# A change to a kernel

A Trainium2 kernel in Tile. Each change is traced through the code before it is run; then its result is given, and at the end why.

## The inputs

From the reference program:

~~~python
D_MODEL = 2048
BATCH = 1
SEQ = 256
DEPTH = 1
D_MIX = D_MODEL
A_HEADS = 4
A_HEAD_DIM = 128
A_VDIM = 2 * A_HEAD_DIM
A_WIDTH = A_HEADS * A_VDIM
Q_BLOCK = 128
M_HEADS = 4
M_QK_DIM = 128
M_VDIM = 256
M_WIDTH = M_HEADS * M_VDIM
M_CHUNK = 128
CONV_K = 4
GATE_CAP = 15.0
D_FF = 256 * ((8 * D_MODEL // 3 + 255) // 256)
EPS = 1e-6
SPLIT_SIZES = [
    A_HEADS * 2 * A_HEAD_DIM,
    A_HEADS * 2 * A_HEAD_DIM,
    A_WIDTH,
    M_HEADS * M_QK_DIM,
    M_HEADS * M_QK_DIM,
    M_WIDTH,
    M_WIDTH,
    M_HEADS,
    M_HEADS,
]
N_IN = sum(SPLIT_SIZES)
kernel_name = 'hymba_style_diffattn_mlstm_macaron'
_drawn_inputs = setup_inputs
def setup_inputs(seed: int = 0) -> dict:
    key = jax.random.key(seed)
    ks = jax.random.split(key, 24)
    f32 = jnp.float32
    def nrm(k, shape, scale):
        return jax.random.normal(k, shape, f32) * scale
    def gain(k, shape):
        return 1.0 + 0.02 * jax.random.normal(k, shape, f32)
    f_bias = jnp.linspace(3.0, 6.0, M_HEADS, dtype=f32)[None, :] + nrm(ks[13], (DEPTH, M_HEADS), 0.1)
    return {
        'x': nrm(ks[0], (BATCH, SEQ, D_MODEL), 1.0),
        'ffn1_norm': gain(ks[1], (DEPTH, D_MODEL)),
        'ffn1_w_gate': nrm(ks[2], (DEPTH, D_MODEL, D_FF), D_MODEL ** -0.5),
        'ffn1_w_up': nrm(ks[3], (DEPTH, D_MODEL, D_FF), D_MODEL ** -0.5),
        'ffn1_w_down': nrm(ks[4], (DEPTH, D_FF, D_MODEL), D_FF ** -0.5),
        'mix_norm': gain(ks[5], (DEPTH, D_MODEL)),
        'w_in': nrm(ks[6], (DEPTH, D_MODEL, N_IN), D_MODEL ** -0.5),
        'lam_q1': nrm(ks[7], (DEPTH, A_HEAD_DIM), 0.1),
        'lam_k1': nrm(ks[8], (DEPTH, A_HEAD_DIM), 0.1),
        'lam_q2': nrm(ks[9], (DEPTH, A_HEAD_DIM), 0.1),
        'lam_k2': nrm(ks[10], (DEPTH, A_HEAD_DIM), 0.1),
        'attn_head_norm': gain(ks[11], (DEPTH, A_HEADS, A_VDIM)),
        'conv_w': nrm(ks[12], (DEPTH, CONV_K, 1, 2 * M_HEADS * M_QK_DIM), CONV_K ** -0.5),
        'conv_b': nrm(ks[14], (DEPTH, 2 * M_HEADS * M_QK_DIM), 0.01),
        'b_igate': nrm(ks[15], (DEPTH, M_HEADS), 0.1),
        'b_fgate': f_bias,
        'mlstm_head_norm': gain(ks[16], (DEPTH, M_HEADS, M_VDIM)),
        'w_out': nrm(ks[17], (DEPTH, D_MIX, D_MODEL), D_MIX ** -0.5),
        'ffn2_norm': gain(ks[18], (DEPTH, D_MODEL)),
        'ffn2_w_gate': nrm(ks[19], (DEPTH, D_MODEL, D_FF), D_MODEL ** -0.5),
        'ffn2_w_up': nrm(ks[20], (DEPTH, D_MODEL, D_FF), D_MODEL ** -0.5),
        'ffn2_w_down': nrm(ks[21], (DEPTH, D_FF, D_MODEL), D_FF ** -0.5),
        'final_norm': gain(ks[22], (D_MODEL,)),
    }
def setup_inputs(seed=0):
    import zlib
    import numpy as np
    out = dict(_drawn_inputs(seed))
    spreads = {}
    factors = {'ffn1_norm': 5.133,
     'mix_norm': 2.869,
     'lam_k1': 3.802,
     'lam_q2': 3.709,
     'attn_head_norm': 142.518,
     'conv_b': 64.0,
     'b_igate': 200.0,
     'mlstm_head_norm': 188.994,
     'ffn2_norm': 28.343,
     'final_norm': 22.564}
    for name, (base, spread) in spreads.items():
        noise = np.random.default_rng([zlib.crc32(name.encode()), seed]).standard_normal(out[name].shape)
        drawn = base * np.exp(spread * noise) if base else spread * noise
        out[name] = __import__('jax').numpy.asarray(drawn.astype(out[name].dtype))
    for name, factor in factors.items():
        out[name] = (out[name] * factor).astype(out[name].dtype)
    return out
~~~

## The kernel

This version passes the check below. Parts that the changes do not touch are left out, as marked.

~~~python
import functools
import math
from contextlib import ExitStack
import concourse.bass as bass
import concourse.tile as tile
from concourse import mybir
from concourse._compat import with_exitstack
F32 = mybir.dt.float32
F32R = mybir.dt.float32r
BF16 = mybir.dt.bfloat16
AF = mybir.ActivationFunctionType
ALU = mybir.AluOpType
AX = mybir.AxisListType
PSUM = bass.MemoryType.PSUM
P = 128
D = 2048
S = 256
NT = S // P
KD = D // P
F = 5632
KF = F // P
CW = 512
NH = 4
DK = 128
VD = 256
EPS = 1e-6
CAP = 15.0
LAM_INIT = 0.8 - 0.6 * math.exp(0.0)
NEG = -1.0e30
UK = 2
NP = 4
PARTS = (4, 4, 3)
LK = 4
AHEAD = 400
XLATE = 75
WARM = 10
FLUSH = 3
G_FFN1, G_MIX, G_FFN2, G_CW, G_CB, G_ATT, G_ML = 0, 16, 32, 48, 80, 88, 96
N_PAR = 104
@with_exitstack
def tile_trunk_layer(ctx: ExitStack, tc: tile.TileContext, x, xt, par, bias_if, lamv, fnorm,
                     wg1, wu1, wd1, wqk0, wqk1, wqk2, win, wout, wg2, wu2, wd2, out):
    nc = tc.nc
    const = ctx.enter_context(tc.tile_pool(name="const", bufs=1))
    big = ctx.enter_context(tc.tile_pool(name="big", bufs=1))
    slots = ctx.enter_context(tc.tile_pool(name="slots", bufs=22))
    work = ctx.enter_context(tc.tile_pool(name="work", bufs=8))
    wr = ctx.enter_context(tc.tile_pool(name="wr", bufs=4))
    wrp = ctx.enter_context(tc.tile_pool(name="wrp", bufs=3))
    wsp = ctx.enter_context(tc.tile_pool(name="wsp", bufs=4))
    small = ctx.enter_context(tc.tile_pool(name="small", bufs=2))
    ps_acc = ctx.enter_context(tc.tile_pool(name="ps_acc", bufs=6, space=PSUM))
    ps_tr = ctx.enter_context(tc.tile_pool(name="ps_tr", bufs=2, space=PSUM))
    wqk = [wqk0, wqk1, wqk2]
    uid = [0]
    def nm(s):
        uid[0] += 1
        return f"{s}_{uid[0]}"
    prm = const.tile([P, N_PAR], F32, name="prm")
    nc.scalar.dma_start(prm, par)
    zeros = work.tile([P, CW], BF16, tag="w", name="zeros")
    nc.vector.memset(zeros, 0.0)
    touch = const.tile([1, 2], F32, name="touch")
    nc.vector.memset(touch, 0.0)
    nc.scalar.copy(touch[:, 0:1], touch[:, 1:2])
    warm = ps_tr.tile([P, CW], F32, tag="tr", name="warm")
    for _ in range(WARM):
        nc.tensor.matmul(warm, zeros[:, 0:P], zeros, start=True, stop=True)
    ident = const.tile([P, P], F32, name="ident")
    nc.gpsimd.memset(ident, 0.0)
    nc.gpsimd.affine_select(out=ident, in_=ident, compare_op=ALU.not_equal, fill=1.0, base=0,
                            pattern=[[-1, P]], channel_multiplier=1)
    ones = const.tile([P, P], F32, name="ones")
    nc.gpsimd.memset(ones, 1.0)
    upper = const.tile([P, P], F32, name="upper")
    nc.gpsimd.affine_select(out=upper, in_=ones, compare_op=ALU.is_ge, fill=0.0, base=0,
                            pattern=[[1, P]], channel_multiplier=-1)
    mhalf = const.tile([P, 8], F32, name="mhalf")
    nc.gpsimd.memset(mhalf, -0.5)
    ident_b = const.tile([P, P], BF16, name="ident_b")
    nc.vector.tensor_copy(ident_b, ident)
    mask_qk = const.tile([P, P], BF16, name="mask_qk")
# ... lines 83 to 85 left out
    mask_kq = const.tile([P, P], BF16, name="mask_kq")
# ... lines 87 to 89 left out
    nsel = const.tile([NH, NH, P], F32, name="nsel")
    nc.vector.tensor_scalar(nsel, ident[0:NH, 0:NH].unsqueeze(2).to_broadcast([NH, NH, P]),
                            -1.0, None, op0=ALU.mult)
    xres = big.tile([P, NT, D], F32, name="xres")
    def split_gain(src, gcol, hi, lo):
        nc.scalar.activation(hi, src, AF.Copy, scale=prm[:, gcol:gcol + 1])
        nc.vector.scalar_tensor_tensor(lo, src, prm[:, gcol:gcol + 1], hi.bitcast(F32),
                                       op0=ALU.mult, op1=ALU.subtract)
    def split(src, hi, lo):
        nc.scalar.copy(hi, src)
        nc.vector.tensor_tensor(out=lo, in0=src, in1=hi.bitcast(F32), op=ALU.subtract)
    def pair_tiles(pool, tag, shape):
        return (pool.tile(shape, F32R, tag=tag + "h", name=nm(tag + "h")),
                pool.tile(shape, F32R, tag=tag + "l", name=nm(tag + "l")))
    def load_w(src, pieces):
        raw = wr.tile([P, LK, src.shape[2]], F32, tag="raw", name=nm("raw"))
        with tc.high_priority(offset=AHEAD):
            o = 0
            for n in pieces:
                nc.sync.dma_start(raw[:, o:o + n, :], src[:, o:o + n, :])
                o += n
        return raw
    def split_w(raw, pieces):
        hi, lo = pair_tiles(wsp, "w", list(raw.shape))
        with tc.high_priority(offset=AHEAD):
            o = 0
            for n in pieces:
                split(raw[:, o:o + n, :], hi[:, o:o + n, :], lo[:, o:o + n, :])
                o += n
        return hi, lo
    def mm3(acc, lh, ll, rh, rl, first, last, on=False):
        nc.tensor.matmul(acc, lh, rh, start=first, stop=False, skip_group_check=on)
        nc.tensor.matmul(acc, lh, rl, start=False, stop=False, skip_group_check=on)
        nc.tensor.matmul(acc, ll, rh, start=False, stop=last, skip_group_check=on)
    def halves(xp, k, hb):
        if ("pair", k // 2) in xp:
            xh, xl = xp["pair", k // 2]
            i = 2 * (k % 2) + hb
            return xh[:, i, :], xl[:, i, :]
        xh, xl = xp[k // 4]
        sl = slice(hb * P, (hb + 1) * P)
        return xh[:, k % 4, sl], xl[:, k % 4, sl]
    pending = []
    def flush():
        for f in pending:
            f()
        pending.clear()
    def linear(xp, w, nk, last_units=1, ahead=None, in_pieces=False, w0=0):
        n = w.shape[3]
        accs = [ps_acc.tile([P, CW], F32, tag="acc", name=nm("acc"))[:, 0:n] for _ in range(NT)]
        def products(hb, u, rh, rl):
            for t in range(UK):
                k = u * UK + t
                mm3(accs[hb], *halves(xp, k, hb), rh[:, t, :], rl[:, t, :], k == 0, k == nk - 1)
        nu = nk // UK
        tail = []
        for u in range(nu):
            if u == FLUSH:
                flush()
            if ahead is not None and u % 2 == 0:
                ahead(u)
                ahead(u + 1)
            o = u * UK % LK
            if o == 0:
                raw = load_w(w[w0 + u * UK // LK],
                             (LK,) if not in_pieces else (UK, UK) if u else (1, 1, UK))
            rh, rl = split_w(raw[:, o:o + UK, :], (1, 1) if u == 0 and in_pieces else (UK,))
            products(0, u, rh, rl)
            if u < nu - last_units:
                products(1, u, rh, rl)
            else:
                tail.append((u, rh, rl))
        for t in tail:
            products(1, *t)
        return accs
    def rsq(ssum, n, div, name):
        v = small.tile([P, n], F32, tag="rsq_v", name=nm("rsqv"))
        nc.vector.tensor_scalar(v, ssum, 1.0 / div, EPS, op0=ALU.mult, op1=ALU.add)
        r = small.tile([P, n], F32, tag=name, name=nm(name))
        nc.gpsimd.tensor_tensor(out=r, in0=v, in1=mhalf[:, 0:n], op=ALU.pow)
        return r
    def square_sum(src, acc, scale=1.0):
        j = small.tile([P, CW], BF16, tag="junk", name=nm("junk"), bufs=1)
        nc.scalar.activation(j[:, 0:src.shape[-1]], src, AF.Square, scale=scale, accum_out=acc)
    def finish_norm(parts):
        tot = small.tile([P, NT], F32, tag="tot", name=nm("tot"))
        nc.vector.tensor_reduce(out=tot, in_=parts, axis=AX.X, op=ALU.add)
        return rsq(tot, NT, float(D), "rstd")
    def chunk_to_xt(c, gbase, xp, pairs=False):
        if not pairs:
            hi, lo = (slots.tile([P, 4, S], F32R, tag="s", name=nm("xt")) for _ in range(2))
            xp[c] = (hi, lo)
        for j in range(0, 4, 2):
            tr = ps_tr.tile([P, 2, S], F32, tag="tr", name=nm("tr"))
# ... lines 184 to 196 left out
    A1, B1, A2, B2, S1, S2, S3, S4 = range(8)
    def gained(src, gcol):
        g = slots.tile([P, 8, P], F32, tag="s", name=nm("xg"))
        for i in range(2):
            nc.scalar.activation(g[:, 2 * i:2 * i + 2, :].rearrange("p a b -> p (a b)"), src[:, i, :],
                                 AF.Copy, scale=prm[:, gcol + i:gcol + i + 1])
        return g
    def sum_tiles(xp, pair):
        xp["pair", pair] = tuple(slots.tile([P, 8, P], F32R, tag="s", name=nm("xs")) for _ in range(2))
        return xp["pair", pair]
    def sums(g):
        for o, a, b, op in ((S1, B1, B2, ALU.subtract), (S3, A1, B1, ALU.subtract),
                            (S2, S1, A1, ALU.subtract), (S4, A2, S2, ALU.add)):
            nc.vector.tensor_tensor(out=g[:, o, :], in0=g[:, a, :], in1=g[:, b, :], op=op)
    def residual(accs, c, scale, parts):
        for hb in range(NT):
            xs = xres[:, hb, c * CW:(c + 1) * CW]
            nc.vector.scalar_tensor_tensor(xs, accs[hb], scale, xs, op0=ALU.mult, op1=ALU.add)
            if parts is not None:
                square_sum(xs, parts[:, hb, c:c + 1])
    def hid_transposes(hs, hi, lo):
        for j in range(0, 4, 2):
            tr = ps_tr.tile([P, 2, S], F32, tag="tr", name=nm("tr"))
            for i in range(2):
                for hb in range(NT):
                    nc.tensor.transpose(tr[:, i, hb * P:(hb + 1) * P],
                                        hs[hb][:, (j + i) * P:(j + i + 1) * P], ident)
            split(tr, hi[:, j:j + 2, :], lo[:, j:j + 2, :])
    def wk(name):
        return work.tile([P, CW], F32, tag="w", name=nm(name))
    def gate(src, r):
        s = wk("sg")
        nc.scalar.activation(s, src, AF.Silu, scale=r)
        return s
    def gated(src, r, s):
        h = wk("hv")
        nc.vector.scalar_tensor_tensor(h, src, r, s, op0=ALU.mult, op1=ALU.mult)
        return h
    def soon(extra=40):
        return tc.high_priority(offset=AHEAD + extra)
    def paired(xp, wa, wb, nk, after_a):
        def bank():
            return ps_acc.tile([P, CW], F32, tag="acc", name=nm("acc"))
        def prod(acc, x, xi, w, wi, first, last, on=False):
            mm3(acc, x[0][:, xi, :], x[1][:, xi, :], w[0][:, wi, :], w[1][:, wi, :], first, last, on)
        def part(src, dst, i):
            split(src, dst[0][:, i, :], dst[1][:, i, :])
        def plain(w, k, accs, firsts, lasts, ons, hbs=(0, 1)):
            raw = wrp.tile([P, UK, CW], F32, tag="rawp", name=nm("rawp"))
            with tc.high_priority(offset=AHEAD):
                nc.sync.dma_start(raw, w[k // LK][:, k % LK:k % LK + UK, :])
            rh, rl = split_w(raw, (UK,))
            for hb in hbs:
                for t in range(UK):
                    mm3(accs[hb], *halves(xp, k + t, hb), rh[:, t, :], rl[:, t, :],
                        firsts[hb] and t == 0, lasts and t == UK - 1, ons[hb])
        raws = []
        n11, n21, p1, p7, p5, p6 = (bank() for _ in range(6))
        last = NP - 1
        late = None
        def late_p6(j, w, i):
            prod(p6, xp["pair", j], S2, w, i, j == 0, j == last)
        for j in range(NP):
            if j == 1:
                flush()
            x, k = xp["pair", j], 2 * j
            plain(wa, 2 * NP + k, (n11, n21), (j == 0,) * 2, False, (False,) * 2)
            raw = wr.tile([P, 4, CW], F32, tag="raw", name=nm("raw"))
            raws.append(raw)
            with tc.high_priority(offset=AHEAD):
                nc.sync.dma_start(raw[:, 0:2, :], wa[k // LK][:, k % LK:k % LK + 2, :])
                nc.sync.dma_start(raw[:, 2:4, :], wb[k // LK][:, k % LK:k % LK + 2, :])
                e = pair_tiles(wsp, "w", [P, 2, CW])
                part(raw[:, 0, :], e, 0)
                if late is not None:
                    part(late[:, 0, :], e, 1)
                    nc.gpsimd.dma_start(late[:, 0, :], late[:, 1, :], accum_op=ALU.add)
                nc.vector.tensor_tensor(out=raw[:, 0:4:2, :], in0=raw[:, 0:4:3, :],
                                        in1=raw[:, 2:3, :].to_broadcast([P, 2, CW]), op=ALU.add)
                f = pair_tiles(wsp, "w", [P, 2, CW])
                split(raw[:, 0:4:2, :], *f)
                nc.vector.tensor_tensor(out=raw[:, 0, :], in0=raw[:, 0, :], in1=raw[:, 3, :], op=ALU.add)
            prod(p1, x, A1, e, 0, j == 0, j == last)
            if late is not None:
                late_p6(j - 1, e, 1)
            prod(p7, x, S3, f, 1, j == 0, j == last)
            prod(p5, x, S1, f, 0, j == 0, j == last)
            late = raw
        with tc.high_priority(offset=AHEAD):
            e = pair_tiles(wsp, "w", [P, 2, CW])
            part(late[:, 0, :], e, 1)
            nc.gpsimd.dma_start(late[:, 0, :], late[:, 1, :], accum_op=ALU.add)
        late_p6(last, e, 1)
        u1, u2, u3, v = wk("u1"), wk("u2"), wk("u3"), wk("v")
        with soon():
            nc.scalar.copy(u1, p1)
            nc.vector.tensor_tensor(out=u2, in0=p6, in1=u1, op=ALU.add)
            nc.vector.tensor_tensor(out=u3, in0=p7, in1=u2, op=ALU.add)
            nc.vector.tensor_tensor(out=v, in0=p5, in1=u3, op=ALU.subtract)
        n12, n22 = p5, bank()
        def second(j):
            with tc.high_priority(offset=AHEAD):
                t = pair_tiles(wsp, "w", [P, 2, CW])
                split(raws[j][:, 0:2, :], *t)
            prod(n11, xp["pair", j], A2, t, 1, False, j == last)
            prod(n21, xp["pair", j], B2, t, 0, False, j == last)
        def third(j0):
            with tc.high_priority(offset=AHEAD):
                t = pair_tiles(wsp, "w", [P, 2, CW])
                for i in range(2):
                    part(raws[j0 + i][:, 3, :], t, i)
            for i in range(2):
                prod(n12, xp["pair", j0 + i], S4, t, i, False, False, True)
        def up(i, hbs=(0, 1)):
            plain(wb, 2 * NP + 2 * i, (n12, n22), (False, i == 0), i == NP - 1, (True, False), hbs)
        second(0)
        second(1)
        up(0)
        third(0)
        second(2)
        up(1)
        second(3)
        with soon():
            nc.vector.tensor_tensor(out=u1, in0=n11, in1=u1, op=ALU.add)
            nc.vector.tensor_tensor(out=u3, in0=n21, in1=u3, op=ALU.add)
            after_a([u1, u3])
        third(2)
        up(2)
        up(3)
        with soon():
            nc.vector.tensor_tensor(out=u2, in0=n12, in1=u2, op=ALU.subtract)
            nc.vector.tensor_tensor(out=v, in0=n22, in1=v, op=ALU.add)
        return [u2, v]
    def hidden(xp, rstd, wg, wu, chunks, first=None):
        hid = []
        for c in chunks:
            if c == 0 and first is not None:
                ag = linear(xp, wg[c], KD, ahead=first, in_pieces=True)
                r = rstd()
                sg = [gate(ag[hb], r[:, hb:hb + 1]) for hb in range(NT)]
                au = linear(xp, wu[c], KD)
            else:
                sg = []
                r = rstd()
                au = paired(xp, wg[c], wu[c], KD,
                            lambda ag: sg.extend(gate(ag[hb], r[:, hb:hb + 1]) for hb in range(NT)))
            with soon():
                hs = [gated(au[hb], r[:, hb:hb + 1], sg[hb]) for hb in range(NT)]
            hi = slots.tile([P, 4, S], F32R, tag="s", name=nm("hidh"))
            lo = slots.tile([P, 4, S], F32R, tag="s", name=nm("hidl"))
            pending.append(functools.partial(hid_transposes, hs, hi, lo))
            hid.append((hi, lo))
        return hid
    def ffn(xp, rstd, wg, wu, wd, finish, first=None):
        done = 0
        for part, n in enumerate(PARTS):
            hid = hidden(xp, rstd, wg, wu, range(done, done + n), first)
            for c in range(4):
                finish(c, functools.partial(linear, dict(enumerate(hid)), wd[c], n * 4, w0=done), part,
                       part == len(PARTS) - 1)
            done += n
    xp1 = {}
    gs = []
    def load_xt(u):
        k = u * UK
        c, o = k // 4, k % 4
        raw = slots.tile([P, UK, S], F32, tag="s", name=nm("xraw"))
        with tc.high_priority(offset=AHEAD):
            nc.sync.dma_start(raw, xt[:, k:k + UK, :])
            if u < NP:
                hi, lo = sum_tiles(xp1, u)
                for t in range(UK):
                    sl = slice(2 * t, 2 * t + 2)
                    split_gain(raw[:, t, :], G_FFN1 + k + t, hi[:, sl, :].rearrange("p a b -> p (a b)"),
                               lo[:, sl, :].rearrange("p a b -> p (a b)"))
                gs.append((raw, u, hi, lo))
            else:
                if o == 0:
                    xp1[c] = tuple(slots.tile([P, 4, S], F32R, tag="s", name=nm("xt")) for _ in range(2))
                hi, lo = xp1[c]
                for t in range(UK):
                    split_gain(raw[:, t, :], G_FFN1 + k + t, hi[:, o + t, :], lo[:, o + t, :])
        if u >= KD // UK - NP:
            raw, u0, hi, lo = gs.pop(0)
            g = gained(raw, G_FFN1 + u0 * UK)
            sums(g)
            split(g[:, 4:8, :], hi[:, 4:8, :], lo[:, 4:8, :])
        if u >= KD // UK - NT:
            hb = u - (KD // UK - NT)
            with tc.high_priority(offset=AHEAD - XLATE):
                nc.sync.dma_start(xres[:, hb, :], x[hb * P:(hb + 1) * P, :])
    parts1 = small.tile([P, NT, 4], F32, tag="parts", name="parts1")
    r1 = {}
    def rstd1():
        if not r1:
            for hb in range(NT):
                for c in range(4):
                    square_sum(xres[:, hb, c * CW:(c + 1) * CW], parts1[:, hb, c:c + 1])
            r1[0] = finish_norm(parts1)
        return r1[0]
    def mixt(shape, dt=F32, name="mx"):
        if math.prod(shape[1:]) <= 2 * (VD + 1):
            return work.tile(shape, dt, tag="w", name=nm(name))
        return slots.tile(shape, dt, tag="s", name=nm(name))
    parts2 = small.tile([P, NT, 4], F32, tag="parts", name="parts2")
    xp2 = {}
    def finish1(c, product, part, last):
        accs = product()
        residual(accs, c, 0.5, parts2 if last else None)
        if last:
            pending.append(functools.partial(chunk_to_xt, c, G_MIX, xp2))
    ffn(xp1, rstd1, wg1, wu1, wd1, finish1, first=load_xt)
    bif = const.tile([P, 8], F32, name="bif")
# ... lines 410 to 413 left out
    lsum = const.tile([P, 2], F32, name="lsum")
    nc.vector.tensor_reduce(out=lsum, in_=lv[:, 0:2, :], axis=AX.X, op=ALU.add)
    lexp = const.tile([P, 2], F32, name="lexp")
    nc.scalar.activation(lexp, lsum, AF.Exp)
    nlam = const.tile([P, 1], F32, name="nlam")
    nc.vector.tensor_tensor(out=nlam, in0=lexp[:, 1:2], in1=lexp[:, 0:1], op=ALU.subtract)
    nc.vector.tensor_scalar(nlam, nlam, -LAM_INIT, None, op0=ALU.add)
    gatt = const.tile([P, 8], F32, name="gatt")
    nc.vector.tensor_scalar(gatt, prm[:, G_ATT:G_ATT + 8], 1.0 - LAM_INIT, None, op0=ALU.mult)
    rm = {}
    def rstd2():
        if not rm:
            rm[0] = finish_norm(parts2)
        return rm[0]
    def evac(accs, dst):
        r = rstd2()
        for hb in range(NT):
            nc.scalar.activation(dst[hb], accs[hb], AF.Copy, scale=r[:, hb:hb + 1])
    def col_transposes(srcs, nct):
        t = mixt([P, nct, S], name="colT")
        def run():
            for j in range(0, nct, 2):
                tr = ps_tr.tile([P, 2, S], F32, tag="tr", name=nm("tr"))
                for i in range(2):
                    for hb in range(NT):
                        nc.tensor.transpose(tr[:, i, hb * P:(hb + 1) * P],
                                            srcs[hb][:, (j + i) * P:(j + i + 1) * P], ident)
                nc.scalar.copy(t[:, j:j + 2, :], tr)
        pending.append(run)
        return t
    def proj_T(c):
        accs = linear(xp2, win[c], KD)
        t = mixt([P, NT, CW], name="pj")
        evac(accs, [t[:, hb, :] for hb in range(NT)])
        return col_transposes([t[:, hb, :] for hb in range(NT)], 4)
    def conv_silu(src, i0):
        acc = mixt([P, NH, S], name="cv")
        for h in range(NH):
# ... lines 452 to 463 left out
    gp = const.tile([P, NT, 8], F32, name="gp")
    done = 0
    for c, w in enumerate(wqk):
        accs = linear(xp2, w, KD)
# ... lines 468 to 476 left out
        def run(t=t, nct=nct, done=done):
            for j in range(nct):
                i = done + j
                tr = ps_tr.tile([P, S], F32, tag="tr", name=nm("tr"))
                for hb in range(NT):
                    nc.tensor.transpose(tr[:, hb * P:(hb + 1) * P], t[:, hb, j * P:(j + 1) * P], ident)
                nc.scalar.copy(mT[i // NH][:, i % NH, :], tr)
# ... lines 484 to 488 left out
    def ct(shape, name):
        return const.tile(shape, F32, name=name)
# ... lines 491 to 515 left out
    mb = ps_acc.tile([P, CW], F32, tag="acc", name="mb")
# ... lines 517 to 529 left out
    mg = ps_acc.tile([P, CW], F32, tag="acc", name="mg")
    for hb in range(NT):
# ... lines 532 to 547 left out
    mm = ps_acc.tile([P, CW], F32, tag="acc", name="mmc")
    for hb in range(NT):
# ... lines 550 to 560 left out
        accs = linear(xp2, win[j], KD)
        for hb in range(NT):
# ... lines 563 to 568 left out
    for h in range(NH):
        rr = ps_acc.tile([P, CW], F32, tag="acc", name=nm("rr"))
# ... lines 571 to 578 left out
        st = ps_acc.tile([P, CW], F32, tag="acc", name=nm("st"))
# ... lines 580 to 583 left out
    def proj_tok(c0):
        ts = [mixt([P, 2, CW], name="pt") for _ in range(NT)]
        for j in range(2):
            accs = linear(xp2, win[c0 + j], KD)
            evac(accs, [ts[hb][:, j, :] for hb in range(NT)])
        return [t.rearrange("p a b -> p (a b)") for t in ts]
    den8 = ct([P, NT, NH], "den8")
    hms = [mixt([P, NH, VD], name="hm") for _ in range(NT)]
    for h in range(NH):
        for hb in range(NT):
            ps = ps_acc.tile([P, CW], F32, tag="acc", name=nm("num"))
# ... lines 595 to 609 left out
    for hb in range(NT):
# ... lines 611 to 623 left out
    for h in range(NH):
        q, k, o = qT[h // 2], kT[h // 2], 2 * (h % 2)
        mx = small.tile([P, 4], F32, tag="amx", name=nm("amx"))
        sm = small.tile([P, 4], F32, tag="asm", name=nm("asm"))
        e = mixt([P, 2, 3 * P], name="aexp")
        for hb in range(NT):
            n = (hb + 1) * P
            ps = ps_acc.tile([P, 2, S], F32, tag="acc", name=nm("sc"))
# ... lines 632 to 644 left out
        for hb in range(NT):
            n = (hb + 1) * P
            nl = small.tile([P, 1], F32, tag="nl", name=nm("nl"))
# ... lines 648 to 652 left out
        tr = ps_tr.tile([P, CW], F32, tag="tr", name=nm("tr"))
# ... lines 654 to 658 left out
    yT = []
    def y_tiles():
        yT.append((mixt([P, 4, S], F32R, "yh"), mixt([P, 4, S], F32R, "yl")))
        return yT[-1]
    def y_transposes(halves, kt, gain):
        hi, lo = yT[kt // 4]
        tr = ps_tr.tile([P, 2, S], F32, tag="tr", name=nm("tr"))
# ... lines 666 to 676 left out
    for h in range(NH):
        if h % 2 == 0:
            y_tiles()
        ps = ps_acc.tile([P, NT, VD], F32, tag="acc", name=nm("av"))
# ... lines 681 to 684 left out
        ss = small.tile([P, NT], F32, tag="ssa", name=nm("ssa"))
        for hb in range(NT):
# ... lines 687 to 689 left out
        for hb in range(NT):
            nc.vector.tensor_scalar(y[:, hb, :], ps[:, hb, :], ra[:, hb:hb + 1], None, op0=ALU.mult)
        pending.append(functools.partial(y_transposes, [y[:, hb, :] for hb in range(NT)], 2 * h, gatt))
    r = rstd2()
    for j in range(2):
        accs = linear(xp2, win[8 + j], KD)
        y_tiles()
        sg = mixt([P, NT, CW], name="og")
        for hb in range(NT):
            nc.scalar.activation(sg[:, hb, :], accs[hb], AF.Sigmoid, scale=r[:, hb:hb + 1])
        for i in range(2):
            h = 2 * j + i
            y = mixt([P, NT, VD], name="yb")
            for hb in range(NT):
                n = hb * NH + h
                nc.vector.scalar_tensor_tensor(y[:, hb, :], hms[hb][:, h, :], fm[:, n:n + 1],
                                               sg[:, hb, i * VD:(i + 1) * VD],
                                               op0=ALU.mult, op1=ALU.mult)
            pending.append(functools.partial(y_transposes, [y[:, hb, :] for hb in range(NT)], 8 + 2 * h,
                                             prm[:, G_ML:G_ML + 8]))
    parts3 = small.tile([P, NT, 4], F32, tag="parts", name="parts3")
    xp3 = {}
    for c in range(4):
        accs = linear(yT, wout[c], KD)
        residual(accs, c, 1.0, parts3)
        pending.append(functools.partial(chunk_to_xt, c, G_FFN2, xp3, c < NP // 2))
    r3 = {}
    def rstd3():
        if not r3:
            r3[0] = finish_norm(parts3)
        return r3[0]
    fn = []
    parts4 = [small.tile([P, 4], F32, tag=f"parts4{hb}", name=f"parts4{hb}") for hb in range(NT)]
    def store(hb):
        tot = small.tile([P, 1], F32, tag="tot4", name=nm("tot"))
        nc.vector.tensor_reduce(out=tot, in_=parts4[hb], axis=AX.X, op=ALU.add)
        r = rsq(tot, 1, float(D), "rstd4")
        for c in (1, 0, 3, 2):
            xs = xres[:, hb, c * CW:(c + 1) * CW]
            if c == 0 or c == 2:
                nc.scalar.activation(xs, xs, AF.Copy, scale=r)
            elif c == 1:
                nc.vector.tensor_scalar(xs, xs, r, None, op0=ALU.mult)
            else:
                nc.vector.scalar_tensor_tensor(xs, xs, r, fn[1][:, 1, :], op0=ALU.mult, op1=ALU.mult)
            (nc.sync if c % 2 else nc.scalar).dma_start(out[hb * P:(hb + 1) * P, c * CW:(c + 1) * CW], xs)
    def finish2(c, product, part, last):
        if not last:
            residual(product(), c, 0.5, None)
            return
        if not fn:
            fn.extend(slots.tile([P, 2, CW], F32, tag="s", name=nm("fn")) for _ in range(2))
            for i in range(2):
                nc.scalar.dma_start(fn[i], fnorm[i * 1024:(i + 1) * 1024].partition_broadcast(P))
        accs = product(last_units=3 if c == 3 else 1)
        for hb in range(NT):
            xs = xres[:, hb, c * CW:(c + 1) * CW]
            nc.vector.scalar_tensor_tensor(xs, accs[hb], 0.5, xs, op0=ALU.mult, op1=ALU.add)
            square_sum(xs, parts4[hb][:, c:c + 1])
            if c < 3:
                nc.vector.tensor_tensor(out=xs, in0=xs, in1=fn[c // 2][:, c % 2, :], op=ALU.mult)
            else:
                store(hb)
    ffn(xp3, rstd3, wg2, wu2, wd2, finish2)
def kernel(**inputs):
    import numpy as np
    import concourse.bacc as bacc
    from concourse.bass_utils import run_bass_kernel_spmd
    a = {k: np.asarray(v) for k, v in inputs.items()}
    def chunks(w, cw=CW):
        k, n = w.shape
        return np.ascontiguousarray(
            w.reshape(k // (LK * P), LK, P, n // cw, cw).transpose(3, 0, 2, 1, 4))
    x = np.ascontiguousarray(a["x"][0])
    win = a["w_in"][0]
    rows = [a["ffn1_norm"][0].reshape(16, P), a["mix_norm"][0].reshape(16, P),
            a["ffn2_norm"][0].reshape(16, P), a["conv_w"][0].reshape(32, P),
            a["conv_b"][0].reshape(8, P), a["attn_head_norm"][0].reshape(8, P),
            a["mlstm_head_norm"][0].reshape(8, P)]
    arrays = {
        "x": x,
        "xt": np.ascontiguousarray(x.reshape(S, KD, P).transpose(2, 1, 0)),
        "par": np.ascontiguousarray(np.concatenate(rows, axis=0).T),
        "bias_if": np.concatenate([a["b_igate"][0], a["b_fgate"][0]]),
        "lamv": np.concatenate([a["lam_q1"][0], a["lam_q2"][0], a["lam_k1"][0], a["lam_k2"][0]]),
        "fnorm": np.ascontiguousarray(a["final_norm"]),
        "wg1": chunks(a["ffn1_w_gate"][0]),
        "wu1": chunks(a["ffn1_w_up"][0]),
        "wd1": chunks(a["ffn1_w_down"][0]),
        "wqk0": chunks(np.concatenate([win[:, 6144:], win[:, 3072:3456]], axis=1), 392)[0],
        "wqk1": chunks(win[:, 3456:3840], 384)[0],
        "wqk2": chunks(win[:, 3840:4096], 256)[0],
        "win": chunks(np.concatenate([win[:, 4096:5120], win[:, 0:3072], win[:, 5120:6144]], axis=1)),
        "wout": chunks(a["w_out"][0]),
        "wg2": chunks(a["ffn2_w_gate"][0]),
        "wu2": chunks(a["ffn2_w_up"][0]),
        "wd2": chunks(a["ffn2_w_down"][0]),
    }
    nc = bacc.Bacc("TRN2", target_bir_lowering=False, num_devices=1)
    feed, args = {}, []
    for name, v in arrays.items():
        feed[f"in_{name}_dram"] = v
        args.append(nc.dram_tensor(f"in_{name}_dram", v.shape, mybir.dt.from_np(v.dtype),
                                   kind="ExternalInput").ap())
    args.append(nc.dram_tensor("out_0_dram", (S, D), F32, kind="ExternalOutput").ap())
    with tile.TileContext(nc) as tc:
        tile_trunk_layer(tc, *args)
    r = run_bass_kernel_spmd(nc, [feed], core_ids=[0])
    return r.results[0]["out_0_dram"].reshape(1, S, D)
~~~

## The check

Each version is built for the chip and then run in the instruction-level simulator with its race detector on. The run must end, and the outputs must be finite and agree with the reference within bounds. A version can fail by a data race, a semaphore race, a deadlock, NaN or inf, wrong values, a read of memory that it has not written, or a refusal by the build. The simulator fills memory that was never written with NaN and refuses most reads of bytes that still belong to an earlier tile. Tile gives a tile its slot at its first write; tiles of one tag take their slots in the order in which the code first writes them, while other ready work may be reordered; a deadlock over slots is found when the kernel is built.

## Change 1, to the kernel above

~~~diff
--- before.py
+++ after.py
@@ -34,6 +34,7 @@
 AHEAD = 400
 XLATE = 75
 WARM = 10
+LAST_UNITS = 3
 FLUSH = 3
 G_FFN1, G_MIX, G_FFN2, G_CW, G_CB, G_ATT, G_ML = 0, 16, 32, 48, 80, 88, 96
 N_PAR = 104
@@ -43,10 +44,10 @@
     nc = tc.nc
     const = ctx.enter_context(tc.tile_pool(name="const", bufs=1))
     big = ctx.enter_context(tc.tile_pool(name="big", bufs=1))
-    slots = ctx.enter_context(tc.tile_pool(name="slots", bufs=22))
+    slots = ctx.enter_context(tc.tile_pool(name="slots", bufs=20))
     work = ctx.enter_context(tc.tile_pool(name="work", bufs=8))
     wr = ctx.enter_context(tc.tile_pool(name="wr", bufs=4))
-    wrp = ctx.enter_context(tc.tile_pool(name="wrp", bufs=3))
+    wrp = ctx.enter_context(tc.tile_pool(name="wrp", bufs=5))
     wsp = ctx.enter_context(tc.tile_pool(name="wsp", bufs=4))
     small = ctx.enter_context(tc.tile_pool(name="small", bufs=2))
     ps_acc = ctx.enter_context(tc.tile_pool(name="ps_acc", bufs=6, space=PSUM))
@@ -134,9 +135,15 @@
         for f in pending:
             f()
         pending.clear()
-    def linear(xp, w, nk, last_units=1, ahead=None, in_pieces=False, w0=0):
+    def load_unit(w, k):
+        raw = wrp.tile([P, UK, CW], F32, tag="rawp", name=nm("rawp"))
+        with tc.high_priority(offset=AHEAD):
+            nc.sync.dma_start(raw, w[k // LK][:, k % LK:k % LK + UK, :])
+        return raw
+    def units(accs, xp, w, nk, last_units=1, ahead=None, in_pieces=False, w0=0,
+              fine=False):
         n = w.shape[3]
-        accs = [ps_acc.tile([P, CW], F32, tag="acc", name=nm("acc"))[:, 0:n] for _ in range(NT)]
+        accs += [ps_acc.tile([P, CW], F32, tag="acc", name=nm("acc"))[:, 0:n] for _ in range(NT)]
         def products(hb, u, rh, rl):
             for t in range(UK):
                 k = u * UK + t
@@ -150,17 +157,27 @@
                 ahead(u)
                 ahead(u + 1)
             o = u * UK % LK
-            if o == 0:
-                raw = load_w(w[w0 + u * UK // LK],
-                             (LK,) if not in_pieces else (UK, UK) if u else (1, 1, UK))
-            rh, rl = split_w(raw[:, o:o + UK, :], (1, 1) if u == 0 and in_pieces else (UK,))
+            if fine:
+                rh, rl = split_w(load_unit(w, w0 * LK + u * UK), (UK,))
+            else:
+                if o == 0:
+                    raw = load_w(w[w0 + u * UK // LK],
+                                 (LK,) if not in_pieces else (UK, UK) if u else (1, 1, UK))
+                rh, rl = split_w(raw[:, o:o + UK, :], (1, 1) if u == 0 and in_pieces else (UK,))
             products(0, u, rh, rl)
             if u < nu - last_units:
                 products(1, u, rh, rl)
             else:
                 tail.append((u, rh, rl))
+            if u < nu - 1:
+                yield
         for t in tail:
             products(1, *t)
+        yield
+    def linear(xp, w, nk, **kw):
+        accs = []
+        for _ in units(accs, xp, w, nk, **kw):
+            pass
         return accs
     def rsq(ssum, n, div, name):
         v = small.tile([P, n], F32, tag="rsq_v", name=nm("rsqv"))
@@ -234,126 +251,137 @@
         return h
     def soon(extra=40):
         return tc.high_priority(offset=AHEAD + extra)
-    def paired(xp, wa, wb, nk, after_a):
-        def bank():
-            return ps_acc.tile([P, CW], F32, tag="acc", name=nm("acc"))
-        def prod(acc, x, xi, w, wi, first, last, on=False):
-            mm3(acc, x[0][:, xi, :], x[1][:, xi, :], w[0][:, wi, :], w[1][:, wi, :], first, last, on)
-        def part(src, dst, i):
-            split(src, dst[0][:, i, :], dst[1][:, i, :])
-        def plain(w, k, accs, firsts, lasts, ons, hbs=(0, 1)):
-            raw = wrp.tile([P, UK, CW], F32, tag="rawp", name=nm("rawp"))
-            with tc.high_priority(offset=AHEAD):
-                nc.sync.dma_start(raw, w[k // LK][:, k % LK:k % LK + UK, :])
-            rh, rl = split_w(raw, (UK,))
-            for hb in hbs:
+    def bank():
+        return ps_acc.tile([P, CW], F32, tag="acc", name=nm("acc"))
+    class Paired:
+        def __init__(self, xp, wa, wb, nk):
+            self.xp, self.wa, self.wb, self.nk = xp, wa, wb, nk
+            self.raws = []
+        def prod(self, acc, j, xi, w, wi, first, last, on=False):
+            xh, xl = self.xp["pair", j]
+            mm3(acc, xh[:, xi, :], xl[:, xi, :], w[0][:, wi, :], w[1][:, wi, :], first, last, on)
+        def first(self):
+            self.p1, self.p6, self.p7, self.p5 = (bank() for _ in range(4))
+            for j in range(NP):
+                k = 2 * j
+                raw = wr.tile([P, 4, CW], F32, tag="raw", name=nm("raw"))
+                self.raws.append(raw)
+                at, end = j == 0, j == NP - 1
+                with tc.high_priority(offset=AHEAD):
+                    nc.sync.dma_start(raw[:, 0:2, :], self.wa[k // LK][:, k % LK:k % LK + 2, :])
+                    nc.sync.dma_start(raw[:, 2:4, :], self.wb[k // LK][:, k % LK:k % LK + 2, :])
+                    f = pair_tiles(wsp, "w", [P, 2, CW])
+                    sums = wrp.tile([P, 2, CW], F32, tag="rawp", name=nm("sums"))
+                    nc.vector.tensor_tensor(out=sums, in0=raw[:, 0:4:3, :],
+                                            in1=raw[:, 2:3, :].to_broadcast([P, 2, CW]), op=ALU.add)
+                    nc.vector.tensor_tensor(out=raw[:, 2, :], in0=sums[:, 0, :], in1=raw[:, 3, :], op=ALU.add)
+                    e = pair_tiles(wsp, "w", [P, 2, CW])
+                    split(sums, *f)
+                    split(raw[:, 0:3:2, :], *e)
+                self.prod(self.p5, j, S1, f, 0, at, end)
+                self.prod(self.p7, j, S3, f, 1, at, end)
+                self.prod(self.p1, j, A1, e, 0, at, end)
+                self.prod(self.p6, j, S2, e, 1, at, end)
+                with tc.high_priority(offset=AHEAD):
+                    nc.gpsimd.dma_start(raw[:, 2, :], raw[:, 1, :], accum_op=ALU.add)
+                yield
+        def combine(self):
+            u1, u2, u3 = wk("u1"), wk("u2"), wk("u3")
+            p1, p5, p6, p7 = self.p1, self.p5, self.p6, self.p7
+            with soon():
+                nc.scalar.copy(u1, p1)
+                nc.vector.tensor_tensor(out=u2, in0=p6, in1=u1, op=ALU.add)
+                nc.vector.tensor_tensor(out=p7, in0=p7, in1=u2, op=ALU.add)
+                nc.scalar.copy(u3, p7)
+                nc.vector.tensor_tensor(out=p6, in0=p5, in1=u3, op=ALU.subtract)
+                nc.vector.tensor_tensor(out=p5, in0=p5, in1=u2, op=ALU.subtract)
+        def plain(self, w, i, accs):
+            k = 2 * NP + UK * i
+            rh, rl = split_w(load_unit(w, k), (UK,))
+            for hb in range(NT):
                 for t in range(UK):
-                    mm3(accs[hb], *halves(xp, k + t, hb), rh[:, t, :], rl[:, t, :],
-                        firsts[hb] and t == 0, lasts and t == UK - 1, ons[hb])
-        raws = []
-        n11, n21, p1, p7, p5, p6 = (bank() for _ in range(6))
-        last = NP - 1
-        late = None
-        def late_p6(j, w, i):
-            prod(p6, xp["pair", j], S2, w, i, j == 0, j == last)
-        for j in range(NP):
-            if j == 1:
-                flush()
-            x, k = xp["pair", j], 2 * j
-            plain(wa, 2 * NP + k, (n11, n21), (j == 0,) * 2, False, (False,) * 2)
-            raw = wr.tile([P, 4, CW], F32, tag="raw", name=nm("raw"))
-            raws.append(raw)
-            with tc.high_priority(offset=AHEAD):
-                nc.sync.dma_start(raw[:, 0:2, :], wa[k // LK][:, k % LK:k % LK + 2, :])
-                nc.sync.dma_start(raw[:, 2:4, :], wb[k // LK][:, k % LK:k % LK + 2, :])
-                e = pair_tiles(wsp, "w", [P, 2, CW])
-                part(raw[:, 0, :], e, 0)
-                if late is not None:
-                    part(late[:, 0, :], e, 1)
-                    nc.gpsimd.dma_start(late[:, 0, :], late[:, 1, :], accum_op=ALU.add)
-                nc.vector.tensor_tensor(out=raw[:, 0:4:2, :], in0=raw[:, 0:4:3, :],
-                                        in1=raw[:, 2:3, :].to_broadcast([P, 2, CW]), op=ALU.add)
-                f = pair_tiles(wsp, "w", [P, 2, CW])
-                split(raw[:, 0:4:2, :], *f)
-                nc.vector.tensor_tensor(out=raw[:, 0, :], in0=raw[:, 0, :], in1=raw[:, 3, :], op=ALU.add)
-            prod(p1, x, A1, e, 0, j == 0, j == last)
-            if late is not None:
-                late_p6(j - 1, e, 1)
-            prod(p7, x, S3, f, 1, j == 0, j == last)
-            prod(p5, x, S1, f, 0, j == 0, j == last)
-            late = raw
-        with tc.high_priority(offset=AHEAD):
-            e = pair_tiles(wsp, "w", [P, 2, CW])
-            part(late[:, 0, :], e, 1)
-            nc.gpsimd.dma_start(late[:, 0, :], late[:, 1, :], accum_op=ALU.add)
-        late_p6(last, e, 1)
-        u1, u2, u3, v = wk("u1"), wk("u2"), wk("u3"), wk("v")
-        with soon():
-            nc.scalar.copy(u1, p1)
-            nc.vector.tensor_tensor(out=u2, in0=p6, in1=u1, op=ALU.add)
-            nc.vector.tensor_tensor(out=u3, in0=p7, in1=u2, op=ALU.add)
-            nc.vector.tensor_tensor(out=v, in0=p5, in1=u3, op=ALU.subtract)
-        n12, n22 = p5, bank()
-        def second(j):
-            with tc.high_priority(offset=AHEAD):
-                t = pair_tiles(wsp, "w", [P, 2, CW])
-                split(raws[j][:, 0:2, :], *t)
-            prod(n11, xp["pair", j], A2, t, 1, False, j == last)
-            prod(n21, xp["pair", j], B2, t, 0, False, j == last)
-        def third(j0):
-            with tc.high_priority(offset=AHEAD):
-                t = pair_tiles(wsp, "w", [P, 2, CW])
+                    mm3(accs[hb], *halves(self.xp, k + t, hb), rh[:, t, :], rl[:, t, :],
+                        False, k + t == self.nk - 1, True)
+        def second(self):
+            n11, n21, n12 = self.p1, self.p7, self.p5
+            def bare(j):
+                with tc.high_priority(offset=AHEAD):
+                    t = pair_tiles(wsp, "w", [P, 2, CW])
+                    split(self.raws[j][:, 1:3, :], *t)
+                self.prod(n11, j, A2, t, 0, False, False, True)
+                self.prod(n21, j, B2, t, 1, False, False, True)
+            def upper(j0):
+                with tc.high_priority(offset=AHEAD):
+                    t = pair_tiles(wsp, "w", [P, 2, CW])
+                    for i in range(2):
+                        split(self.raws[j0 + i][:, 3, :], t[0][:, i, :], t[1][:, i, :])
                 for i in range(2):
-                    part(raws[j0 + i][:, 3, :], t, i)
-            for i in range(2):
-                prod(n12, xp["pair", j0 + i], S4, t, i, False, False, True)
-        def up(i, hbs=(0, 1)):
-            plain(wb, 2 * NP + 2 * i, (n12, n22), (False, i == 0), i == NP - 1, (True, False), hbs)
-        second(0)
-        second(1)
-        up(0)
-        third(0)
-        second(2)
-        up(1)
-        second(3)
-        with soon():
-            nc.vector.tensor_tensor(out=u1, in0=n11, in1=u1, op=ALU.add)
-            nc.vector.tensor_tensor(out=u3, in0=n21, in1=u3, op=ALU.add)
-            after_a([u1, u3])
-        third(2)
-        up(2)
-        up(3)
-        with soon():
-            nc.vector.tensor_tensor(out=u2, in0=n12, in1=u2, op=ALU.subtract)
-            nc.vector.tensor_tensor(out=v, in0=n22, in1=v, op=ALU.add)
-        return [u2, v]
-    def hidden(xp, rstd, wg, wu, chunks, first=None):
+                    self.prod(n12, j0 + i, S4, t, i, False, False, True)
+            bare(0)
+            self.plain(self.wa, 0, (n11, n21))
+            flush()
+            bare(1)
+            upper(0)
+            self.plain(self.wa, 1, (n11, n21))
+            bare(2)
+            self.plain(self.wa, 2, (n11, n21))
+            bare(3)
+            upper(2)
+            self.plain(self.wa, 3, (n11, n21))
+            return [n11, n21]
+        def third(self):
+            for i in range(NP):
+                self.plain(self.wb, i, (self.p5, self.p6))
+                yield
+    def weave(main, other, n):
+        for _ in main:
+            for _ in range(n):
+                next(other, None)
+        for _ in other:
+            pass
+    def hidden(xp, rstd, wg, wu, chunks, other, first=None):
         hid = []
+        def inner(ag, au):
+            r = rstd()
+            sg = [gate(ag[hb], r[:, hb:hb + 1]) for hb in range(NT)]
+            hi = slots.tile([P, 4, S], F32R, tag="s", name=nm("hidh"))
+            lo = slots.tile([P, 4, S], F32R, tag="s", name=nm("hidl"))
+            hid.append((hi, lo))
+            def end():
+                with soon():
+                    hs = [gated(au[hb], r[:, hb:hb + 1], sg[hb]) for hb in range(NT)]
+                pending.append(functools.partial(hid_transposes, hs, hi, lo))
+            return end
         for c in chunks:
             if c == 0 and first is not None:
-                ag = linear(xp, wg[c], KD, ahead=first, in_pieces=True)
-                r = rstd()
-                sg = [gate(ag[hb], r[:, hb:hb + 1]) for hb in range(NT)]
-                au = linear(xp, wu[c], KD)
-            else:
-                sg = []
-                r = rstd()
-                au = paired(xp, wg[c], wu[c], KD,
-                            lambda ag: sg.extend(gate(ag[hb], r[:, hb:hb + 1]) for hb in range(NT)))
-            with soon():
-                hs = [gated(au[hb], r[:, hb:hb + 1], sg[hb]) for hb in range(NT)]
-            hi = slots.tile([P, 4, S], F32R, tag="s", name=nm("hidh"))
-            lo = slots.tile([P, 4, S], F32R, tag="s", name=nm("hidl"))
-            pending.append(functools.partial(hid_transposes, hs, hi, lo))
-            hid.append((hi, lo))
+                ag, au = linear(xp, wg[c], KD, ahead=first, in_pieces=True), []
+                other = (units(au, xp, wu[c], KD, fine=True), inner(ag, au), 2)
+                continue
+            p = Paired(xp, wg[c], wu[c], KD)
+            stream, end, n = other
+            weave(p.first(), stream, n)
+            p.combine()
+            end()
+            other = (p.third(), inner(p.second(), (p.p5, p.p6)), 1)
+        for _ in other[0]:
+            pass
+        other[1]()
         return hid
-    def ffn(xp, rstd, wg, wu, wd, finish, first=None):
+    def ffn(xp, rstd, wg, wu, wd, finish, other, first=None):
         done = 0
         for part, n in enumerate(PARTS):
-            hid = hidden(xp, rstd, wg, wu, range(done, done + n), first)
+            hid = hidden(xp, rstd, wg, wu, range(done, done + n), other, first)
+            last = part == len(PARTS) - 1
             for c in range(4):
-                finish(c, functools.partial(linear, dict(enumerate(hid)), wd[c], n * 4, w0=done), part,
-                       part == len(PARTS) - 1)
+                accs = []
+                stream = units(accs, dict(enumerate(hid)), wd[c], n * 4, w0=done,
+                               last_units=LAST_UNITS if c == 3 and last else 1,
+                               fine=c == 3 and not last)
+                other = (stream, functools.partial(finish, c, accs, last), n // 2)
+                if last or c < 3:
+                    for _ in stream:
+                        pass
+                    other[1]()
             done += n
     xp1 = {}
     gs = []
@@ -400,12 +428,11 @@
         return slots.tile(shape, dt, tag="s", name=nm(name))
     parts2 = small.tile([P, NT, 4], F32, tag="parts", name="parts2")
     xp2 = {}
-    def finish1(c, product, part, last):
-        accs = product()
+    def finish1(c, accs, last):
         residual(accs, c, 0.5, parts2 if last else None)
         if last:
             pending.append(functools.partial(chunk_to_xt, c, G_MIX, xp2))
-    ffn(xp1, rstd1, wg1, wu1, wd1, finish1, first=load_xt)
+    ffn(xp1, rstd1, wg1, wu1, wd1, finish1, None, first=load_xt)
     bif = const.tile([P, 8], F32, name="bif")
     nc.scalar.dma_start(bif, bias_if.partition_broadcast(P))
     lv = mixt([P, 4, P], name="lv")
@@ -709,10 +736,16 @@
                                              prm[:, G_ML:G_ML + 8]))
     parts3 = small.tile([P, NT, 4], F32, tag="parts", name="parts3")
     xp3 = {}
-    for c in range(4):
-        accs = linear(yT, wout[c], KD)
+    def finish_out(c, accs):
         residual(accs, c, 1.0, parts3)
         pending.append(functools.partial(chunk_to_xt, c, G_FFN2, xp3, c < NP // 2))
+    for c in range(4):
+        accs = []
+        stream = units(accs, yT, wout[c], KD, fine=c == 3)
+        if c < 3:
+            for _ in stream:
+                pass
+            finish_out(c, accs)
     r3 = {}
     def rstd3():
         if not r3:
@@ -733,15 +766,14 @@
             else:
                 nc.vector.scalar_tensor_tensor(xs, xs, r, fn[1][:, 1, :], op0=ALU.mult, op1=ALU.mult)
             (nc.sync if c % 2 else nc.scalar).dma_start(out[hb * P:(hb + 1) * P, c * CW:(c + 1) * CW], xs)
-    def finish2(c, product, part, last):
+    def finish2(c, accs, last):
         if not last:
-            residual(product(), c, 0.5, None)
+            residual(accs, c, 0.5, None)
             return
         if not fn:
             fn.extend(slots.tile([P, 2, CW], F32, tag="s", name=nm("fn")) for _ in range(2))
             for i in range(2):
                 nc.scalar.dma_start(fn[i], fnorm[i * 1024:(i + 1) * 1024].partition_broadcast(P))
-        accs = product(last_units=3 if c == 3 else 1)
         for hb in range(NT):
             xs = xres[:, hb, c * CW:(c + 1) * CW]
             nc.vector.scalar_tensor_tensor(xs, accs[hb], 0.5, xs, op0=ALU.mult, op1=ALU.add)
@@ -750,7 +782,7 @@
                 nc.vector.tensor_tensor(out=xs, in0=xs, in1=fn[c // 2][:, c % 2, :], op=ALU.mult)
             else:
                 store(hb)
-    ffn(xp3, rstd3, wg2, wu2, wd2, finish2)
+    ffn(xp3, rstd3, wg2, wu2, wd2, finish2, (stream, functools.partial(finish_out, 3, accs), 2), None)
 def kernel(**inputs):
     import numpy as np
     import concourse.bacc as bacc
~~~

### Trace

1. Hunks in order.
   - Constants: `LAST_UNITS = 3` is added.
   - Pools: `slots` goes from 22 to 20, `wrp` from 3 to 5.
   - `linear` becomes a wrapper over generator `units`; `load_unit` loads two k-tiles into tag `rawp`.
   - `paired` becomes class `Paired` (`first`, `combine`, `plain`, `second`, `third`). It uses four `acc` banks, a `sums` tile in `rawp`, and engine writes into PSUM p5, p6, p7.
   - `weave`, `hidden` and `ffn` run one stream's units between the steps of `first`.
   - `finish1`, `finish_out`, `finish2` now take `accs`; the fourth `wout` chunk is woven into the second FFN.

2. Space. A slot's largest tile is `[P, 4, S]` or `[P, 8, P]` F32, 4096 bytes per partition. A `rawp` tile is `[P, 2, 512]` F32, 4096 bytes. Two fewer and two more give a net change of 0. `work` and `wsp` keep their counts.

3. Is the algebra kept? Let w0, w1 be rows of `wa` and w2, w3 of `wb` in `raw`. `sums` gets raw[0]+raw[2] and raw[3]+raw[2], since `0:4:3` picks 0 and 3. Then raw[2] = w0+w2+w3. `split(raw[:, 0:3:2, :], *e)` gives e0 = w0, e1 = w0+w2+w3.
   - p5 = (B1-B2)(w0+w2), p7 = (A1-B1)(w2+w3), p1 = A1·w0, p6 = (B1-B2-A1)(w0+w2+w3).
   - u2 = p6+p1, and u3 = p7+u2 = (B1-B2)w0 - B2(w2+w3).
   - New p6 = p5-u3 = B1·w2+B2·w3: the upper product's second half.
   - New p5 = p5-u2 = A1·w2-(B1-B2-A1)w3. Adding S4·w3, with S4 = A2+B1-B2-A1, gives A1·w2+A2·w3.
   - p1 plus A2·w1 is right. p7, now u3, plus B2·(w0+w1+w2+w3) is B1·w0+B2·w1.
   `bare` splits raw[1:3], so t0 = w1 goes with A2 and t1 = the full sum with B2. All four agree.

4. Does the order inside `combine` destroy an operand? p6 is read for u2 before `out=p6`; p5 is read for `out=p6` before `out=p5`. `nc.scalar.copy(u3, p7)` follows the p7 write. Each DVE operation has one PSUM tensor input (u1, u2, u3 are SBUF), and every PSUM output is F32, so the operands are legal. p7's later matmuls touch the same tile, so its tracked accesses order them behind the copy.

5. Can a matmul accumulate onto data that DVE wrote? The Trainium skill's PSUM page says such writes neither set nor clear `has_written`, and a matmul without `first_mm` adds where the bit is set. At j = 0, `self.prod(..., at, end)` starts each of p5, p7, p1, p6 over a full 512-column bank on 128 partitions, which sets all the bits. Each tile owns its bank, so no other start clears them. Later matmuls pass `False` for start and `True` for `on`. The seed survives.

6. The accumulating DMA `raw[:, 2, :] += raw[:, 1, :]` is issued after `split(raw[:, 0:3:2, :], *e)` and before `bare`. Its overlap with raw[2] is on a tracked tile both ways. It is issued from GpSimd, as an accumulate must be. raw[1] is not changed.

7. PSUM count with six `acc` banks. During the weave the live ones are four of the new `Paired` and two of the stream. For a previous `third` these two are p5 and p6. Its p1 and p7 were last read by the gates in `inner`, emitted before the next `first`. Is there a seventh? At chunk 1 of the first FFN, `ag` is read by its gates in `inner` before the weave, leaving `au` plus four: six. At the second FFN, the `wout` stream plus four: six. Down chunks start after `other[1]()` has read p5 and p6. No bank waits on a reader later in the code than its new first write.

8. Generator counts. `first` yields four times. `units` with nk = 16 has eight units and yields eight times; n = 2 consumes all, and the final loop of `weave` drains the rest. `third` yields four with n = 1. Parts handing a stream on have n = 4, so `n // 2` is 2. `accs += [...]` mutates the list held by `end` or the partial, and both read it only after draining.

9. Are transposes emitted before their readers? A hidden chunk's `end` puts `hid_transposes` in `pending`; the next `second` calls `flush()`. The part's last one is flushed at u = 3 of down chunk 0. That tile is first read at u = 6 for n = 4 and u = 4 for n = 3. Closed.

10. Second FFN entry. Chunk 0 of `xp3` is flushed in `wout` chunk 1, chunk 1 in `wout` chunk 2, so pairs 0 to 3 exist before `first`. Chunk 2 is flushed at u = 3 of the woven stream. Chunk 3 is queued by `finish_out(3)` after the weave and flushed after `self.plain(self.wa, 0, ...)`, which needs only k = 8, 9 from chunk 2; k = 12 comes at `plain(wa, 2)`. `p.second()` is evaluated before `inner` calls `rstd3`, and `parts3` is complete by then.

11. Rings `wr`, `wsp`, `rawp`, `w`. Four `raw` tiles are held from `first` to `second`; could a woven stream ask for a fifth? Every woven `units` has `fine=True`, and `third` uses `load_unit`, so they take `rawp`. `sums` is freed by its split. A unit's `wsp` pair is not held over a yield; only the unwoven last chunk keeps three. In `w`: two sg, u1 to u3 and two hv make seven of eight.

12. Slots at 20. FFN: `x` holds 8 pair tiles and 4 plain ones, `hid` at most 8: exactly 20. The old `hid` lives on into the next part's weave; the new one is first written by the transposes flushed in a later `second`, after that down stream. At the second FFN `yT` has 8, pairs 8, chunk 2 two: 18, and chunk 3 is first written after the stream. `fn` takes two when at most 6 of `hid` must remain. The output-gate loop needs about 17: `xp2` 8, `yT` 6, `hms` 2, `sg` 1.

13. The mLSTM and attention middle also draws on `slots` through `mixt`. Many of its lines, and part of `chunk_to_xt`, are left out, so its peak cannot be formed. The printed attention tiles (`xp2` 8, `qT` 2, `kT` 2, values 2, `hms` 2, one `aexp`) come to 17. No printed line exceeds 20.

14. `load_unit(w, w0 * LK + u * UK)`: w0 counts blocks of LK = 4 tiles, so the index `k // LK` starts at w0. `load_unit` is only used on 512-wide weights; the narrow `wqk` keep `load_w`.

15. Weighing. No fault was found. The riskiest new access is the accumulation onto DVE-written p5, p6 and p7, closed by the starting matmuls at j = 0, which set every bit. The remaining doubt is the slot peak in the left-out middle, which would appear as a deadlock in the build. The forecast is that the version passes.

Verdict before the run: it passes the check (chance of passing: 77 in 100).

### Result

The version passed the check.

## Why change 1 passed

A near version deadlocked:

~~~text
DeadlockException: Deadlock detected!
Tile rawp_136_793 (needed by I-794, InstDMACopy from kernel.py::293) is waiting for a slot of tag 'rawp' of pool 'wrp' (bufs=3); all of that tag's slots are held by rawp_115_671, rawp_124_725, rawp_129_753.
Tile raw_103_614 (needed by I-615, InstDMACopy from kernel.py::110) is waiting for a slot of tag 'raw' of pool 'wr' (bufs=4); all of that tag's slots are held by raw_66_406, raw_78_468, raw_88_528, raw_98_588.
If the tiles on a line above must be live at the same time, raise bufs= for their tag or give some of them another tag.
  line 820, in kernel: with tile.TileContext(nc) as tc:
~~~

From that version to this one (the hunks that bear on the fault; 2 others are left out):

~~~diff
--- before.py
+++ after.py
@@ -45,8 +45,8 @@
     const = ctx.enter_context(tc.tile_pool(name="const", bufs=1))
     big = ctx.enter_context(tc.tile_pool(name="big", bufs=1))
-    slots = ctx.enter_context(tc.tile_pool(name="slots", bufs=22))
+    slots = ctx.enter_context(tc.tile_pool(name="slots", bufs=20))
     work = ctx.enter_context(tc.tile_pool(name="work", bufs=8))
     wr = ctx.enter_context(tc.tile_pool(name="wr", bufs=4))
-    wrp = ctx.enter_context(tc.tile_pool(name="wrp", bufs=3))
+    wrp = ctx.enter_context(tc.tile_pool(name="wrp", bufs=5))
     wsp = ctx.enter_context(tc.tile_pool(name="wsp", bufs=4))
     small = ctx.enter_context(tc.tile_pool(name="small", bufs=2))
@@ -136,5 +136,11 @@
             f()
         pending.clear()
-    def units(accs, xp, w, nk, last_units=1, ahead=None, in_pieces=False, w0=0):
+    def load_unit(w, k):
+        raw = wrp.tile([P, UK, CW], F32, tag="rawp", name=nm("rawp"))
+        with tc.high_priority(offset=AHEAD):
+            nc.sync.dma_start(raw, w[k // LK][:, k % LK:k % LK + UK, :])
+        return raw
+    def units(accs, xp, w, nk, last_units=1, ahead=None, in_pieces=False, w0=0,
+              fine=False):
         n = w.shape[3]
         accs += [ps_acc.tile([P, CW], F32, tag="acc", name=nm("acc"))[:, 0:n] for _ in range(NT)]
@@ -152,8 +158,11 @@
                 ahead(u + 1)
             o = u * UK % LK
-            if o == 0:
-                raw = load_w(w[w0 + u * UK // LK],
-                             (LK,) if not in_pieces else (UK, UK) if u else (1, 1, UK))
-            rh, rl = split_w(raw[:, o:o + UK, :], (1, 1) if u == 0 and in_pieces else (UK,))
+            if fine:
+                rh, rl = split_w(load_unit(w, w0 * LK + u * UK), (UK,))
+            else:
+                if o == 0:
+                    raw = load_w(w[w0 + u * UK // LK],
+                                 (LK,) if not in_pieces else (UK, UK) if u else (1, 1, UK))
+                rh, rl = split_w(raw[:, o:o + UK, :], (1, 1) if u == 0 and in_pieces else (UK,))
             products(0, u, rh, rl)
             if u < nu - last_units:
@@ -350,5 +356,5 @@
             if c == 0 and first is not None:
                 ag, au = linear(xp, wg[c], KD, ahead=first, in_pieces=True), []
-                other = (units(au, xp, wu[c], KD), inner(ag, au), 2)
+                other = (units(au, xp, wu[c], KD, fine=True), inner(ag, au), 2)
                 continue
             p = Paired(xp, wg[c], wu[c], KD)
@@ -370,5 +376,6 @@
                 accs = []
                 stream = units(accs, dict(enumerate(hid)), wd[c], n * 4, w0=done,
-                               last_units=LAST_UNITS if c == 3 and last else 1)
+                               last_units=LAST_UNITS if c == 3 and last else 1,
+                               fine=c == 3 and not last)
                 other = (stream, functools.partial(finish, c, accs, last), n // 2)
                 if last or c < 3:
@@ -735,5 +742,5 @@
     for c in range(4):
         accs = []
-        stream = units(accs, yT, wout[c], KD)
+        stream = units(accs, yT, wout[c], KD, fine=c == 3)
         if c < 3:
             for _ in stream:
~~~

The easiest place to break was tag `raw`, four slots in `wr`. `self.raws.append(raw)` keeps one tile per trip of `first` until `second` splits it. In the near version the woven stream also took its weights through `load_w`, one `raw` tile per two units: P0, S0, P1, S1, P2, S2, P3, S3. Early S tiles are freed by their splits, but at S3 all four slots hold P0 to P3.

The message shows that state: `raw_103_614` waits, `raw_66_406`, `raw_78_468`, `raw_88_528` and `raw_98_588` hold. Counting `nm` calls fits if the near version's trip made no `sums` tile, a difference that would be in a hunk left out (with `sums` the count would be eleven per trip and six from P3 to S3): ten per trip, two more for the stream's banks in the first, five from P3 to S3. The `rawp` names match the four `plain` loads of `second`, so the stream is likely `wu[0]`.

The cycle likely closes through `wsp`: S3's split pair must be first written before the pairs of `second`, and those splits release P0 to P3. The stuck `rawp` load is the consequence.

The deciding rule, from the check's text: a tag's tiles get slots in the code's write order. Now `fine=True` sends every woven `units` stream to `load_unit`, hence `rawp`, whose tiles the next split frees. Whether three `rawp` slots would do was not run.

On a chip. No chip run of this version is shown, and a pass in the simulator leaves that open.

The trace in hindsight. The forecast was right. Step 11 decided it: "Four `raw` tiles are held from `first` to `second`; could a woven stream ask for a fifth?", closed by `fine=True` and `load_unit`. It did not work out the five `rawp` slots or the write order of `wsp` that makes a fifth request fatal. Step 13 rested on left-out lines; the pass settles its doubt about 20 slots for the build. The last step ranked the accumulation onto DVE-written banks as riskiest, while the near version broke on the `raw` ring.

To carry over. When a loop that holds every slot of a tag until a later phase is interleaved with a second stream, list that tag's first writes in code order. Check that the stream never needs a slot whose release comes only after the stream's own later writes.
